# A change to a kernel

A Trainium2 kernel in raw Bass. Each change is traced through the code before it is run; then its result is given, and at the end why.

## The inputs

From the reference program:

~~~python
D_MODEL = 1024
BATCH = 1
SEQ = 512
DEPTH = 2
MEM_LEN = 256
EPS = 1e-6
ROPE_THETA = 500000.0
Q_BLOCK = 128
DIFF_HEADS = 8
DIFF_HEAD_DIM = 64
DIFF_V_DIM = 2 * DIFF_HEAD_DIM
DIFF_ROT_DIM = DIFF_HEAD_DIM // 4
DIFF_QK_WIDTH = DIFF_HEADS * 2 * DIFF_HEAD_DIM
DIFF_V_WIDTH = DIFF_HEADS * DIFF_V_DIM
DIFF_LAMBDA_STD = 0.1
MLA_HEADS = 8
MLA_Q_LORA = 512
MLA_KV_LORA = 256
MLA_NOPE_DIM = 64
MLA_ROPE_DIM = 32
MLA_V_DIM = 64
MLA_QK_DIM = MLA_NOPE_DIM + MLA_ROPE_DIM
MLA_V_WIDTH = MLA_HEADS * MLA_V_DIM
CROSS_HEADS = 4
CROSS_HEAD_DIM = 128
CROSS_WIDTH = CROSS_HEADS * CROSS_HEAD_DIM
N_BRANCHES = 3
FFN_HIDDEN = -(-8 * D_MODEL // (3 * 256)) * 256
IN_SIZES = (DIFF_QK_WIDTH, DIFF_QK_WIDTH, DIFF_V_WIDTH, MLA_Q_LORA, MLA_KV_LORA, MLA_ROPE_DIM, CROSS_WIDTH, N_BRANCHES * D_MODEL)
IN_COLS = sum(IN_SIZES)
IN_SPLIT_POINTS = tuple(sum(IN_SIZES[:j + 1]) for j in range(len(IN_SIZES) - 1))
kernel_name = "hybrid_diffattn_mla_memxattn_gated_trunk"
def setup_inputs(seed: int = 0) -> dict:
    key = jax.random.key(seed)
    ks = iter(jax.random.split(key, 32))
    def w(shape):
        return jax.random.normal(next(ks), shape, jnp.float32) * (shape[-2] ** -0.5)
    def gain(shape):
        return 1.0 + 0.02 * jax.random.normal(next(ks), shape, jnp.float32)
    x = jax.random.normal(next(ks), (BATCH, SEQ, D_MODEL), jnp.float32)
    mem = jax.random.normal(next(ks), (BATCH, MEM_LEN, D_MODEL), jnp.float32)
    offsets = jax.random.randint(next(ks), (BATCH, 1), 0, 1024, dtype=jnp.int32)
    positions = offsets + jnp.arange(SEQ, dtype=jnp.int32)[None, :]
    return {
        "x": x,
        "mem": mem,
        "positions": positions,
        "attn_norm_w": gain((DEPTH, D_MODEL)),
        "w_in": w((DEPTH, D_MODEL, IN_COLS)),
        "diff_lambda": DIFF_LAMBDA_STD * jax.random.normal(next(ks), (DEPTH, 4, DIFF_HEAD_DIM), jnp.float32),
        "diff_subln_w": gain((DEPTH, DIFF_V_DIM)),
        "w_o_diff": w((DEPTH, DIFF_V_WIDTH, D_MODEL)),
        "mla_q_norm_w": gain((DEPTH, MLA_Q_LORA)),
        "mla_w_uq": w((DEPTH, MLA_Q_LORA, MLA_HEADS * MLA_QK_DIM)),
        "mla_kv_norm_w": gain((DEPTH, MLA_KV_LORA)),
        "mla_w_ukv": w((DEPTH, MLA_KV_LORA, MLA_HEADS * (MLA_NOPE_DIM + MLA_V_DIM))),
        "w_o_mla": w((DEPTH, MLA_V_WIDTH, D_MODEL)),
        "mem_norm_w": gain((DEPTH, D_MODEL)),
        "w_mem_kv": w((DEPTH, D_MODEL, 2 * CROSS_WIDTH)),
        "w_o_cross": w((DEPTH, CROSS_WIDTH, D_MODEL)),
        "w_out": w((DEPTH, D_MODEL, D_MODEL)),
        "ffn_norm_w": gain((DEPTH, D_MODEL)),
        "w_gate_up": w((DEPTH, D_MODEL, 2 * FFN_HIDDEN)),
        "w_down": w((DEPTH, FFN_HIDDEN, D_MODEL)),
        "final_norm_w": gain((D_MODEL,)),
    }
def setup_inputs(seed=0):
    import zlib
    import numpy as np
    out = dict(_drawn_inputs(seed))
    spreads = {}
    factors = {'attn_norm_w': 2.793,
     'diff_subln_w': 4.478,
     'mla_q_norm_w': 8.0,
     'mla_kv_norm_w': 8.0,
     'mem_norm_w': 8.0,
     'ffn_norm_w': 2.901,
     'final_norm_w': 2.949}
    for name, (base, spread) in spreads.items():
        noise = np.random.default_rng([zlib.crc32(name.encode()), seed]).standard_normal(out[name].shape)
        drawn = base * np.exp(spread * noise) if base else spread * noise
        out[name] = __import__('jax').numpy.asarray(drawn.astype(out[name].dtype))
    for name, factor in factors.items():
        out[name] = (out[name] * factor).astype(out[name].dtype)
    return out
~~~

## The kernel

This version passes the check below. Parts that the changes do not touch are left out, as marked.

~~~python
import math
from contextlib import ExitStack
import numpy as np
import concourse.bass as bass
from concourse import mybir
F32 = mybir.dt.float32
F32R = mybir.dt.float32r
BF16 = mybir.dt.bfloat16
I32 = mybir.dt.int32
ACT = mybir.ActivationFunctionType
ALU = mybir.AluOpType
AX = mybir.AxisListType
P = 128
D = 1024
SEQ = 512
MEM = 256
DEPTH = 2
EPS = 1e-6
THETA = 500000.0
KD = D // P
NT = SEQ // P
NM = MEM // P
HEADS = 8
CROSS = 4
ROT_D, ROT_M = 16, 32
Q_LORA, KV_LORA = 512, 256
QT, KVT = Q_LORA // P, KV_LORA // P
FFN = 2816
FT = FFN // P
# ... lines 30 to 35 left out
LN_EXP = "natural_log_exp_and_others"
AHEAD = 3
CAUSAL = NT * (NT + 1) // 2 * P
G_ATTN, G_FFN, G_MEM, G_Q, G_KV, G_SUB, G_LAM, G_N = 0, 8, 16, 24, 28, 30, 31, 32
# ... lines 40 to 43 left out
class Tally:
    def __init__(self, sem, by, before=1, **stages):
        self.sem, self.by, self.start, total = sem, by, {}, 0
        for name, (per, steps) in stages.items():
            self.start[name] = (total, per)
            total += per * steps
        self.total, self.before = total, before
    def at(self, layer, stage, step=0, k=0):
        base, per = self.start[stage]
        return layer * self.total + step * per + (self.before + base + k)
    def index(self, layer, stage, step=0, k=0):
        base, per = self.start[stage]
        return layer * self.total + step * per + (base + k)
    def end(self, layers):
        return self.before + layers * self.total
def build_trunk(nc, x, mem, positions, attn_norm_w, w_in, diff_lambda, diff_subln_w, w_o_diff,
# ... lines 60 to 62 left out
    with ctx:
        def sem(name):
            return ctx.enter_context(nc.semaphore(name))
# ... lines 66 to 73 left out
        xT = here("xT", [P, KD, SEQ])
        h_hi = here("h_hi", [P, KD, SEQ], F32R)
        h_lo = here("h_lo", [P, KD, SEQ], F32R)
        raw = [here(f"raw{s}", [P, KD * P]) for s in range(2)]
        w_hi = [here(f"w_hi{s}", [P, KD * P], F32R) for s in range(4)]
        w_lo = [here(f"w_lo{s}", [P, KD * P], F32R) for s in range(4)]
        tables_d = here("tables_d", [P, 2, SEQ])
# ... lines 81 to 86 left out
        gains = here("gains", [P, P])
# ... lines 88 to 95 left out
        x_sum = here("x_sum", [P, SEQ])
        rstd_x = nc.alloc_sbuf_tensor_at("rstd_x", [P, SEQ], F32, offset=x_sum_at)
        square = here("square", [P, SEQ])
# ... lines 99 to 101 left out
        def at(name, offset, shape, dt=F32):
            return nc.alloc_sbuf_tensor_at(name, shape, dt, offset=base + offset)
        KB = 1024
        outs = at("outs", 0, [P, 16, SEQ])
        outs_lo = at("outs_lo", 0, [P, 16, SEQ], F32R)
        mem_hi = at("mem_hi", 0, [P, KD, MEM], F32R)
        mem_lo = at("mem_lo", 8 * KB, [P, KD, MEM], F32R)
        ckv_raw = at("ckv_raw", 0, [P, KVT, SEQ])
# ... lines 110 to 116 stand in the diff
        ckv_lo = at("ckv_lo", 52 * KB, [P, KVT, SEQ], F32R)
        T = 56 * KB
        p_a = at("p_a", T, [P, CAUSAL])
        p_b = at("p_b", T + 5 * KB, [P, CAUSAL])
        pt_hi = at("pt_hi", T + 10 * KB, [P, CAUSAL], F32R)
        pt_lo = at("pt_lo", T + 15 * KB, [P, CAUSAL], F32R)
        v_hi = at("v_hi", T + 20 * KB, [P, NT, P], F32R)
        v_lo = at("v_lo", T + 22 * KB, [P, NT, P], F32R)
        mv_hi = at("mv_hi", T + 24 * KB, [P, NT, P], F32R)
# ... lines 126 to 135 left out
        pair = at("pair", T + 42 * KB, [P, 2, SEQ])
# ... lines 137 to 141 left out
        hid_hi = at("hid_hi", 0, [P, FT, SEQ], F32R)
        hid_lo = at("hid_lo", 44 * KB, [P, FT, SEQ], F32R)
        sig_f = at("sig_f", 88 * KB, [P, 2, SEQ])
        gated = at("gated", 92 * KB, [P, SEQ])
        hid = at("hid", 94 * KB, [P, 2, SEQ])
# ... lines 147 to 153 stand in the diff
        lam_sum = at("lam_sum", 36 * KB, [P, DEPTH * 2])
        lam_exp = at("lam_exp", 36 * KB + 64, [P, DEPTH * 2])
        mem_ss = at("mem_ss", 36 * KB + 128, [P, NM])
        mem_rstd = at("mem_rstd", 36 * KB + 192, [P, NM])
        pos_i = at("pos_i", 36 * KB + 256, [P, NT], I32)
        pos_f = at("pos_f", 36 * KB + 320, [P, NT])
        freq = at("freq", 36 * KB + 384, [P, 24])
        ang = at("ang", 37 * KB, [P, NT, 24])
        turns = at("turns", 38 * KB, [P, NT, 24])
# ... lines 163 to 166 left out
        rope_t = at("rope_t", 44 * KB, [P, 4, NT, P])
        mem_sq = at("mem_sq", 52 * KB, [P, D])
# ... lines 169 to 173 left out
        flip = [bank("flip0"), bank("flip1")]
        att = bank("att")
        ssq = score[2]
        raw_full = [sem("raw_full0"), sem("raw_full1")]
        SLOTS = dict(C=(4, CROSS), A=(4, 1), B=(4, HEADS), E=(20, 2), F=(4, 2), G=(4, FT // 2), H=(8, 4))
        slot_hi = Tally(sem("slot_hi"), "act", **SLOTS)
# ... lines 180 to 196 left out
        xq_copied = Tally(sem("xq_copied"), "ve", C=(1, CROSS))
        v_copied = Tally(sem("v_copied"), "ve", B=(1, HEADS))
        gate_out = Tally(sem("gate_out"), "ve", E=(12, 2))
        mla_ready = Tally(sem("mla_ready"), "ve", A=(1, 1), B=(2, HEADS))
        diff_ready = Tally(sem("diff_ready"), "ve", B=(2, HEADS))
        SSQ = dict(N1=(1, 1), A=(2, 1), B=(1, HEADS), N2=(1, 1))
        ssq_full = Tally(sem("ssq_full"), "pe", **SSQ)
        ssq_read = Tally(sem("ssq_read"), "act", **SSQ)
        rms_ready = Tally(sem("rms_ready"), "act", **SSQ)
        SQ = dict(C=(1, CROSS), F=(4, 2), H=(2, 4))
        tile_ready = Tally(sem("tile_ready"), "ve", **SQ)
        sq_done = Tally(sem("sq_done"), "act", KD + 1, **SQ)
        sq_added = Tally(sem("sq_added"), "ve", KD + 1, **SQ)
        ckv_copied = Tally(sem("ckv_copied"), "ve", A=(2, 1))
        ckv_squared = Tally(sem("ckv_squared"), "act", A=(2, 1))
        a_squared = Tally(sem("a_squared"), "act", B=(1, HEADS))
        NORM = dict(A=(QT + KVT, 1), F=(4, 2), H=(2, 4))
        pair_ready = Tally(sem("pair_ready"), "ve", KD + 1, **NORM)
# ... lines 215 to 221 stand in the diff
        outs_split = Tally(sem("outs_split"), "ve", E=(16, 1))
        sig_ready = Tally(sem("sig_ready"), "act", E=(12, 2))
        od_used = Tally(sem("od_used"), "ve", E=(4, 2))
        om_used = Tally(sem("om_used"), "ve", E=(4, 2))
# ... lines 226 to 229 left out
        HID = dict(G=(2, FT // 2))
        gate_read = Tally(sem("gate_read"), "ve", **HID)
        silu_sig = Tally(sem("silu_sig"), "act", **HID)
        gate_used = Tally(sem("gate_used"), "ve", **HID)
        hid_ready = Tally(sem("hid_ready"), "ve", **HID)
# ... lines 235 to 251 stand in the diff
            vec_step,
        ]
        def start_counts(engine, by):
            for t in tallies:
                if t.by == by:
                    engine.sem_inc(t.sem, 1)
# ... lines 258 to 279 stand in the diff
                for col, src in parts:
                    n, width = src.shape[1], src.shape[2]
                    sp.dma_start(raw[s % 2][:, col:col + n * width].rearrange("p (k n) -> p k n", k=n),
                                 src).then_inc(raw_full[s % 2], 16)
# ... lines 284 to 328 left out
                            slot(l, "H", jj, 4 * e + c, (0, tiles(w_down, l, k, k + 3, jj * (2 * P) + e * P)),
                                 (3 * P, tiles(w_down, l, k + 3, k + n, jj * (2 * P) + e * P)))
                            k += n
            for s in range(AHEAD + 1):
                sp.wait_ge(slot_lo.sem, slot_lo.end(DEPTH) + s - 1)
# ... lines 334 to 341 left out
        def _(pool):
# ... lines 343 to 382 left out
        def _(pe):
# ... lines 384 to 425 left out
            def causal_flip(l, h, n, part):
# ... lines 427 to 429 left out
                fills = ((0,), (1,)) if part == 0 else ((2, 3),)
# ... lines 431 to 464 left out
            def head(l, h, n):
                if n is not None:
                    project_v(l, n)
                pe.wait_ge(diff_ready.sem, diff_ready.at(l, "B", h, 2))
                causal_scores(l, h, 1, qT, kT, slice(0, 64))
                causal_flip(l, h, 0, 0)
                if n is not None:
                    pe.wait_ge(ssq_read.sem, ssq_read.at(l, "B", h))
# ... lines 473 to 488 left out
                pe.wait_ge(diff_ready.sem, diff_ready.at(l, "B", h + 1 if n is None else n, 0 if n is None else 1))
                mm(proj[1][:, :], ones[:, :], a_sq[:, :], start=True, stop=True).then_inc(ssq_full.sem, 1)
            def cross_scores(l, i):
                pe.wait_ge(kv_copied.sem, kv_copied.at(l, "C", i, 2))
                pe.wait_ge(xq_copied.sem, xq_copied.at(l, "C", i, 1))
# ... lines 494 to 505 left out
            def cross_attend(l, i):
                pe.wait_ge(flip_read.sem, flip_read.at(l, "C", i, 4))
                pe.wait_ge(att_read.sem, att_read.at(l, "C", i))
                product([(att[:, :], v_hi[:, j, :], v_lo[:, j, :], pt_hi[:, j * SEQ:(j + 1) * SEQ], pt_lo[:, j * SEQ:(j + 1) * SEQ])
                         for j in range(NM)]).then_inc(att_full.sem, 1)
            def flip_memory(l, i):
                pe.wait_ge(kv_copied.sem, kv_copied.at(l, "C", i, 2))
                for j in range(NM):
                    b = flip_bank(l, "C", i, j)
                    nc.tensor.transpose(b[:, 0:P], vT[:, j * P:(j + 1) * P], ident[:, :]).then_inc(flip_full.sem, 1)
            def project_xq(l, i, before=None):
                unit(l, "C", i, 0, 0, (kv_copied, kv_copied.at(l, "C", i)), KD, h_rhs, before=before).then_inc(slot_done.sem, 1)
            def project_mem(l, i, s, b, free):
                unit(l, "C", i, s, b, free, KD, lambda k: (mem_hi[:, k, :], mem_lo[:, k, :]), cols=MEM).then_inc(slot_done.sem, 1)
# ... lines 520 to 542 stand in the diff
                sum_squares(l, "N1", 0, x_sum[:, :])
                pe.wait_ge(memh_lo.sem, memh_lo.at(l, "N1", 0, KD))
                project_mem(l, 0, 1, 1, (tile_ready, tile_ready.at(l, "C")))
                project_mem(l, 0, 2, 0, (xq_copied, xq_copied.at(l, "C", 0, 1)))
# ... lines 547 to 560 left out
                pe.wait_ge(sq_added.sem, sq_added.at(l, "F"))
                sum_squares(l, "A", 0, q_sum[:, :])
                cross_flip(l, i)
                unit(l, "A", 0, 1, 1, (tile_ready, tile_ready.at(l, "C", CROSS)), KD, h_rhs).then_inc(slot_done.sem, 1)
                cross_attend(l, i)
                unit(l, "A", 0, 2, 0, (ckv_copied, ckv_copied.at(l, "A", 0, 1)), 4, h_rhs, width=96, stop=False).then_inc(slot_done.sem, 1)
# ... lines 567 to 569 left out
                pe.wait_ge(mla_ready.sem, mla_ready.at(l, "B", 0))
# ... lines 571 to 574 left out
                pe.wait_ge(ssq_read.sem, ssq_read.at(l, "B", 0))
# ... lines 576 to 582 left out
                with pe.Fori(0, 2) as jj:
                    for e in range(4):
                        s = 5 * e
                        unit(l, "E", jj, s, 0, (om_used, om_used.at(l, "E", jj, e)), KD, h_rhs).then_inc(slot_done.sem, 1)
                        if e == 0:
                            pe.wait_ge(ssq_read.sem, ssq_read.at(l, "B", HEADS))
                        unit(l, "E", jj, s + 1, 1, (oc_used, oc_used.at(l, "E", jj, e)), KD, h_rhs).then_inc(slot_done.sem, 1)
                        unit(l, "E", jj, s + 2, 0, (gate_out, gate_out.at(l, "E", jj, 3 * e + 1)), KD, h_rhs).then_inc(slot_done.sem, 1)
# ... lines 591 to 609 left out
                unit(l, "G", 0, 0, 0, (tile_ready, tile_ready.at(l, "F", 1, 3)), KD, h_rhs,
                     before=lambda k: pe.wait_ge(pair_lo.sem, pair_lo.at(l, "F", 0, k + 1))).then_inc(slot_done.sem, 1)
                pe.wait_ge(sq_added.sem, sq_added.at(l, "H"))
                sum_squares(l, "N2", 0, x_sum[:, :])
                unit(l, "G", 0, 1, 1, (tile_ready, tile_ready.at(l, "H")), KD, h_rhs).then_inc(slot_done.sem, 1)
                def gate_up(t, e):
                    unit(l, "G", t, 2 * e, 0, (gate_read, gate_read.at(l, "G", t, e)), KD, h_rhs).then_inc(slot_done.sem, 1)
                    unit(l, "G", t, 2 * e + 1, 1, (hid_ready, hid_ready.at(l, "G", t, e)), KD, h_rhs).then_inc(slot_done.sem, 1)
# ... lines 618 to 626 left out
                                pe.wait_ge(gate_read.sem, gate_read.at(l, "G", FT // 2))
                            if e == 0:
                                pe.wait_ge(hid_split.sem, hid_split.at(l, "G", 0, k + n))
                            unit(l, "H", jj, 4 * e + c, e, (tile_ready, tile_ready.at(l, "H", jj, e - 1)) if c == 0 else None, n, lambda q, k=k: (hid_hi[:, k + q, :], hid_lo[:, k + q, :]),
                                 start=c == 0, stop=c == 3).then_inc(slot_done.sem, 1)
# ... lines 632 to 645 left out
        def _(act):
            sc = nc.scalar
            start_counts(act, "act")
            def copy(out, in_):
                return sc.activation(out, in_, ACT.Copy)
# ... lines 651 to 656 left out
            def exps(l, stage, step, n, k, p, scale):
                _, bias, total, _ = stat[k]
                act.wait_ge(bias_ready.sem, bias_ready.at(l, stage, step, n + 1))
                for t in range(NT):
# ... lines 661 to 665 left out
                    sc.activation(dst, src, ACT.Exp, bias=bias[:, t:t + 1], scale=scale,
                                  accum_out=total[:, t:t + 1]).then_inc(exp_done.sem, 1)
# ... lines 668 to 684 left out
            def squares(l, stage, step, k, src):
                act.wait_ge(tile_ready.sem, tile_ready.at(l, stage, step, k + 1))
                act.wait_ge(sq_added.sem, sq_added.at(l, stage, step, k))
                scale = (Q_LORA if stage == "C" else D) ** -0.5
                sc.activation(square[:, :], src, ACT.Square, scale=scale).then_inc(sq_done.sem, 1)
            def rms(l, stage, step, k, sums=ssq, r=rstd):
                act.wait_ge(ssq_full.sem, ssq_full.at(l, stage, step, k + 1))
                sc.activation(r[:, :], sums[:, :], ACT.Ln, bias=eps[:, 0:1]).then_inc(ssq_read.sem, 1)
                act.wait_ge(ssq_read.sem, ssq_read.at(l, stage, step, k + 1))
                sc.activation(r[:, :], r[:, :], ACT.Exp, scale=-0.5).then_inc(rms_ready.sem, 1)
            def pair_high(l, stage, k, dst, step=0):
                act.wait_ge(pair_ready.sem, pair_ready.at(l, stage, step, k + 1))
                copy(dst, pair[:, k % 2, :]).then_inc(pair_hi.sem, 1)
            def head(l, h, n, e):
# ... lines 699 to 716 left out
                copy(o, att[64:128, :]).then_inc(att_read.sem, 1)
# ... lines 718 to 722 left out
                act.wait_ge(ssq_full.sem, ssq_full.at(l, "B", h))
                sc.activation(a_sq[:, :], att[:, :], ACT.Square, scale=float(P) ** -0.5).then_inc(a_squared.sem, 1)
# ... lines 725 to 733 left out
            def cross_high(l, i):
                act.wait_ge(att_full.sem, att_full.at(l, "C", i))
                for j in range(NM):
                    flip_high(l, "C", i, 2 + j, pt_hi[:, j * SEQ:(j + 1) * SEQ], flip[j][:, :])
            def memory_high(l, i):
                act.wait_ge(att_full.sem, att_full.at(l, "C", i))
                for j in range(NM):
                    flip_high(l, "C", i, j, v_hi[:, j, :], flip[j][:, 0:P])
# ... lines 742 to 791 stand in the diff
                memory_high(l, 0)
                with act.Fori(0, CROSS - 1) as i:
                    cross_step(l, i)
                    split_ahead(l, "C", i + 1, 0)
                    cross_high(l, i)
                    split_ahead(l, "C", i + 1, 1)
                    out_cross(l, i + 1, 1, 1, kT[:, 0:MEM], MEM)
                    split_ahead(l, "C", i + 1, 2)
                    out_cross(l, i + 1, 2, 0, vT[:, 0:MEM], MEM)
# ... lines 801 to 806 left out
                for j in range(KVT):
                    act.wait_ge(ckv_copied.sem, ckv_copied.at(l, "A", 0, j + 1))
                    sc.activation(ckv_sq[:, j, :], ckv_raw[:, j, :], ACT.Square, scale=float(KV_LORA) ** -0.5).then_inc(ckv_squared.sem, 1)
# ... lines 810 to 835 left out
                for k in range(16):
                    copy(outs_hi[:, k, :], outs[:, k, :]).then_inc(outs_split_hi.sem, 1)
                with act.Fori(0, 2) as jj:
                    for e in range(4):
                        for g in range(3):
# ... lines 841 to 843 left out
                            act.wait_ge(gate_out.sem, gate_out.at(l, "E", jj, 3 * e + g + 1))
                            sc.activation(sig[:, g, :], sig[:, g, :], ACT.Sigmoid).then_inc(sig_ready.sem, 1)
# ... lines 846 to 850 left out
                        copy(mix_hi[:, bass.ds(jj * 4 + e, 1), :].rearrange("p a n -> p (a n)"), mix[:, :]).then_inc(mix_split_hi.sem, 1)
# ... lines 852 to 862 left out
                def gate_up(t):
                    for e in range(2):
                        if e:
                            split_ahead(l, "G", t, 2)
                        act.wait_ge(gate_read.sem, gate_read.at(l, "G", t, e + 1))
                        act.wait_ge(gate_used.sem, gate_used.at(l, "G", t))
                        sc.activation(sig_f[:, e, :], gate_n[:, :], ACT.Sigmoid).then_inc(silu_sig.sem, 1)
                        split_ahead(l, "G", t, 2 * e + 1)
                        act.wait_ge(hid_ready.sem, hid_ready.at(l, "G", t, e + 1))
                        copy(hid_hi[:, bass.ds(t * 2 + e, 1), :].rearrange("p a n -> p (a n)"), hid[:, e, :]).then_inc(hid_split_hi.sem, 1)
                    split_ahead(l, "G", t, 4)
                gate_up(0)
# ... lines 875 to 880 stand in the diff
                            if e or c:
                                split_ahead(l, "H", jj, 4 * e + c)
                        if e:
                            split_ahead(l, "H", jj, 8)
                        squares(l, "H", jj, e, xT[:, bass.ds(jj * 2 + e, 1), :].rearrange("p a n -> p (a n)"))
                        pair_high(l, "H", e, h_hi[:, bass.ds(jj * 2 + e, 1), :].rearrange("p a n -> p (a n)"), jj)
            act.wait_ge(ssq_full.sem, ssq_full.end(DEPTH) + 1)
            sc.activation(rstd[:, :], ssq[:, :], ACT.Ln, bias=eps[:, 0:1]).then_inc(ssq_read.sem, 1)
            act.wait_ge(ssq_read.sem, ssq_read.end(DEPTH) + 1)
            sc.activation(rstd[:, :], rstd[:, :], ACT.Exp, scale=-0.5).then_inc(rms_ready.sem, 1)
            for n in range(1, 2 * NT, 2):
                act.wait_ge(y_flipped, n + 1)
                act.wait_ge(y_copied, n)
                copy(y_out[:, n // 2, 512:1024], flip[1][:, :]).then_inc(y_copied, 1)
        @block.vector
        def _(ve):
# ... lines 897 to 901 left out
            def end(stage):
                assert state["n"] == vec_step.start[stage][1], (stage, state["n"])
# ... lines 904 to 917 left out
            def maxima(l, stage, step, n, k, scale):
                top, bias, _, _ = stat[k]
# ... lines 920 to 929 left out
                v.tensor_scalar(bias[:, :], top[:, :], -scale, None, ALU.mult).then_inc(bias_ready.sem, 1)
            def invert(l, stage, step, n, k):
                _, _, total, inv = stat[k]
# ... lines 933 to 939 left out
            def flip_low(l, stage, step, k, dst, src, hi):
                ve.wait_ge(flip_hi.sem, flip_hi.at(l, stage, step, k + 1))
                v.tensor_tensor(dst, src, hi.bitcast(F32), ALU.subtract).then_inc(flip_read.sem, 1)
# ... lines 943 to 985 left out
            def head(l, h, n):
# ... lines 987 to 1013 left out
                ve.wait_ge(rms_ready.sem, rms_ready.at(l, "B", h, 1))
                v.scalar_tensor_tensor(one(outs, h), att[:, :], gl[:, G_SUB:G_SUB + 1], rstd[:, :], ALU.mult, ALU.mult).then_inc(att_read.sem, 1)
                end("B" if n is not None else "L")
            def cross_prob(l, i):
                maxima(l, "C", i, 0, "m", CROSS_SCALE)
                invert(l, "C", i, 0, "m")
                normalise(p_a, stat["m"][3], lambda t: t * MEM, lambda t: MEM).then_inc(prob_ready.sem, 1)
# ... lines 1021 to 1030 left out
            def out_xq(l, i):
                ve.wait_ge(slot_done.sem, slot_done.at(l, "C", i, 1))
                v.tensor_tensor(qT[:, :], proj[0][:, :], rstd_x[:, :], ALU.mult).then_inc(xq_copied.sem, 1)
            def out_v(l, h):
                ve.wait_ge(slot_done.sem, slot_done.at(l, "B", h, 1))
                v.tensor_tensor(vT[:, :], proj[0][:, :], rstd_x[:, :], ALU.mult).then_inc(v_copied.sem, 1)
            def out_cq(l, i):
                ve.wait_ge(slot_done.sem, slot_done.at(l, "C", i, 4))
                v.tensor_tensor(one(cq_raw, i), proj[1][:, :], rstd_x[:, :], ALU.mult).then_inc(tile_ready.sem, 1)
                add_square(l, "C", i, 0, q_sum)
            def out_residual(l, stage, step, k, s, b, tile, gain=None):
                ve.wait_ge(slot_done.sem, slot_done.at(l, stage, step, s))
                v.tensor_tensor(one(xT, tile), one(xT, tile), proj[b][:, :], ALU.add).then_inc(tile_ready.sem, 1)
                if gain is not None:
                    ve.wait_ge(tile_ready.sem, tile_ready.at(l, stage, step, k + 1))
                    ve.wait_ge(pair_lo.sem, pair_lo.at(l, stage, step, k - 1))
                    v.tensor_scalar(pair[:, k % 2, :], one(xT, tile), gains[:, bass.ds(tile + gain, 1)], None, ALU.mult).then_inc(pair_ready.sem, 1)
                add_square(l, stage, step, k, x_sum)
                if gain is not None:
                    ve.wait_ge(pair_hi.sem, pair_hi.at(l, stage, step, k + 1))
                    v.tensor_tensor(one(h_lo, tile), pair[:, k % 2, :], one(h_hi, tile).bitcast(F32), ALU.subtract).then_inc(pair_lo.sem, 1)
            pre = [0]
            def now(ins):
                pre[0] += 1
                ins.then_inc(pre_chain, 1)
                ve.wait_ge(pre_chain, pre[0])
# ... lines 1057 to 1065 stand in the diff
            magic = 1.5 * 2 ** 23
            now(v.tensor_scalar(turns[:, :, :], ang[:, :, :], 1 / (2 * math.pi), magic, ALU.mult, ALU.add))
            now(v.tensor_scalar(turns[:, :, :], turns[:, :, :], -magic, None, ALU.add))
            c1 = 6.28125
            c2 = float(np.float32(math.floor((2 * math.pi - c1) * 2 ** 20) / 2 ** 20))
            c3 = 2 * math.pi - c1 - c2
            for c in (c1, c2, c3):
                now(v.scalar_tensor_tensor(ang[:, :, :], turns[:, :, :], -c, ang[:, :, :], ALU.mult, ALU.add))
            v.tensor_scalar(ang[:, :, :], ang[:, :, :], 3.1415925, -3.1415925, ALU.min, ALU.max).then_inc(pre_vec, 1)
            ve.wait_ge(in_lam, 16)
            pairs = lam_in[:, :, :, :].rearrange("p l (a b) d -> p (l a) b d", b=2)
            now(v.tensor_tensor(lam_prod[:, :, :], pairs[:, :, 0, :], pairs[:, :, 1, :], ALU.mult))
# ... lines 1078 to 1103 stand in the diff
            for c0, half, f0, kind in ((0, 8, 0, 0), (64, 8, 0, 0), (64, 16, 8, 2)):
                f = slice(f0, f0 + half)
                a, b = slice(c0, c0 + half), slice(c0 + half, c0 + 2 * half)
                v.tensor_copy(rope_t[:, kind, :, a], cos_t[:, :, f])
                v.tensor_copy(rope_t[:, kind, :, b], cos_t[:, :, f])
# ... lines 1109 to 1116 stand in the diff
                lam = gains[:, l * G_N + G_LAM:l * G_N + G_LAM + 1]
                now(v.tensor_tensor(lam, lam_exp[:, 2 * l + 1:2 * l + 2], lam_exp[:, 2 * l:2 * l + 1], ALU.subtract))
# ... lines 1119 to 1125 stand in the diff
                ve.wait_ge(gl_ready.sem, gl_ready.at(l, "N1", 0, 1))
                for k in range(KD):
                    ve.wait_ge(memh_hi.sem, memh_hi.at(l, "N1", 0, k + 1))
                    v.scalar_tensor_tensor(mem_lo[:, k, :], mem_n[:, k, :], gl[:, G_MEM + k:G_MEM + k + 1],
                                           mem_hi[:, k, :].bitcast(F32), ALU.mult, ALU.subtract).then_inc(memh_lo.sem, 1)
                rms(l, "N1", 0)
                newton(rstd_x)
# ... lines 1133 to 1139 stand in the diff
                memory_low(l, 0)
                with ve.Fori(0, CROSS - 1) as i:
                    begin(l, "C", i)
                    cross_prob(l, i)
# ... lines 1144 to 1154 left out
                def out_ckv(j):
                    ve.wait_ge(slot_done.sem, slot_done.at(l, "A", 0, j + 1))
                    v.tensor_tensor(ckv_raw[:, j, :], proj[j][:, :], rstd_x[:, :], ALU.mult).then_inc(ckv_copied.sem, 1)
# ... lines 1158 to 1165 left out
                v.tensor_tensor(mkT[64:96, :], mkT[64:96, :], rstd_x[64:96, :], ALU.mult).then_inc(mla_ready.sem, 1)
                ve.wait_ge(mla_ready.sem, mla_ready.at(l, "A", 0, 1))
# ... lines 1168 to 1184 left out
                for k in range(16):
                    ve.wait_ge(outs_split_hi.sem, outs_split_hi.at(l, "E", 0, k + 1))
                    v.tensor_tensor(outs_lo[:, k, :], outs[:, k, :], outs_hi[:, k, :].bitcast(F32), ALU.subtract).then_inc(outs_split.sem, 1)
# ... lines 1188 to 1222 left out
                        ve.wait_ge(slot_done.sem, slot_done.at(l, "G", t, 2 * e + 1))
                        ve.wait_ge(gate_used.sem, gate_used.at(l, "G", t, e))
                        v.tensor_tensor(gate_n[:, :], proj[0][:, :], rstd[:, :], ALU.mult).then_inc(gate_read.sem, 1)
                        ve.wait_ge(silu_sig.sem, silu_sig.at(l, "G", t, e + 1))
                        ve.wait_ge(hid_split.sem, hid_split.at(l, "G", t, e))
                        v.tensor_tensor(gated[:, :], gate_n[:, :], sig_f[:, e, :], ALU.mult).then_inc(gate_used.sem, 1)
                        ve.wait_ge(gate_used.sem, gate_used.at(l, "G", t, e + 1))
                        chain(v.tensor_tensor(gated[:, :], gated[:, :], rstd[:, :], ALU.mult))
                        ve.wait_ge(slot_done.sem, slot_done.at(l, "G", t, 2 * e + 2))
                        v.tensor_tensor(hid[:, e, :], proj[1][:, :], gated[:, :], ALU.mult).then_inc(hid_ready.sem, 1)
                        ve.wait_ge(hid_split_hi.sem, hid_split_hi.at(l, "G", t, e + 1))
# ... lines 1234 to 1250 left out
def kernel(**inputs):
# ... lines 1252 to 1258 left out
    for name in names:
        a = np.ascontiguousarray(inputs[name])
        arrays[f"in_{name}"] = a
        args.append(nc.dram_tensor(f"in_{name}", a.shape, mybir.dt.from_np(a.dtype), kind="ExternalInput").ap())
    args.append(nc.dram_tensor("out", (1, SEQ, D), F32, kind="ExternalOutput").ap())
    args.append(nc.dram_tensor("mem_scratch", (P, KD, MEM), F32, kind="Internal").ap())
    args.append(nc.dram_tensor("table_scratch", (P, 2, SEQ), F32, kind="Internal").ap())
# ... lines 1266 to 1268 left out
~~~

## The check

Each version is built for the chip and then run in the instruction-level simulator with its race detector on. The run must end, and the outputs must be finite and agree with the reference within bounds. A version can fail by a data race, a semaphore race, a deadlock, NaN or inf, wrong values, a read of memory that it has not written, or a refusal by the build. The simulator fills memory that was never written with NaN and refuses most reads of bytes that still belong to an earlier tile.

## Change 1, to the kernel above

~~~diff
--- before.py
+++ after.py
@@ -110,7 +110,7 @@
         ckv_sq = at("ckv_sq", 4 * KB, [P, KVT, SEQ])
         cq_raw = at("cq_raw", 16 * KB, [P, QT, SEQ])
         q_sum = nc.alloc_sbuf_tensor_at("q_sum", [P, SEQ], F32, offset=rstd_at)
-        mem_n = at("mem_n", 32 * KB, [P, KD, MEM])
+        mem_n = at("mem_n", 88 * KB, [P, KD, MEM])
         cq_hi = at("cq_hi", 32 * KB, [P, QT, SEQ], F32R)
         cq_lo = at("cq_lo", 40 * KB, [P, QT, SEQ], F32R)
         ckv_hi = at("ckv_hi", 48 * KB, [P, KVT, SEQ], F32R)
@@ -147,7 +147,6 @@
         gate_n = at("gate_n", 98 * KB, [P, SEQ])
         x_in = at("x_in", 0, [P, NT, D])
         mem_in = at("mem_in", 16 * KB, [P, NM, D])
-        mem_t = at("mem_t", 24 * KB, [P, KD, MEM])
         gain_rows = at("gain_rows", 32 * KB, [P, P])
         lam_in = at("lam_in", 33 * KB, [P, DEPTH, 4, 64])
         lam_prod = at("lam_prod", 35 * KB, [P, DEPTH * 2, 64])
@@ -215,7 +214,7 @@
         pair_hi = Tally(sem("pair_hi"), "act", KD + 1, **NORM)
         pair_lo = Tally(sem("pair_lo"), "ve", KD + 1, **NORM)
         gl_ready = Tally(sem("gl_ready"), "ve", N1=(1, 1))
-        mem_loaded = Tally(sem("mem_loaded"), "dma", 0, N1=(32, 1))
+        mem_loaded = Tally(sem("mem_loaded"), "act", H=(32, 1))
         memh_hi = Tally(sem("memh_hi"), "act", N1=(KD, 1))
         memh_lo = Tally(sem("memh_lo"), "ve", N1=(KD, 1))
         outs_split_hi = Tally(sem("outs_split_hi"), "act", E=(16, 1))
@@ -235,17 +234,18 @@
         hid_split_hi = Tally(sem("hid_split_hi"), "act", **HID)
         hid_split = Tally(sem("hid_split"), "ve", **HID)
         const_step, const_ready = sem("const_step"), sem("const_ready")
-        in_gain, in_x, in_mem, in_pos, in_lam = (sem(n) for n in ("in_gain", "in_x", "in_mem", "in_pos", "in_lam"))
+        in_gain, in_mem, in_pos, in_lam = (sem(n) for n in ("in_gain", "in_mem", "in_pos", "in_lam"))
+        in_x = [sem("in_x0"), sem("in_x1")]
         pre_full, pre_read, pre_act = sem("pre_full"), sem("pre_read"), sem("pre_act")
         pre_chain = sem("pre_chain")
-        pre_vec, mem_stored, mem_scaled, rope_ready = (sem(n) for n in ("pre_vec", "mem_stored", "mem_scaled", "rope_ready"))
+        pre_vec, mem_stored, mem_scaled, rope_ready, x_copied = (sem(n) for n in ("pre_vec", "mem_stored", "mem_scaled", "rope_ready", "x_copied"))
         y_ready, y_flipped, y_copied, stored = sem("y_ready"), sem("y_flipped"), sem("y_copied"), sem("stored")
         vec_step = Tally(sem("vec_step"), "ve", N1=(5, 1), C=(2, CROSS), A=(3, 1), P=(7, 1), B=(14, HEADS - 1), L=(7, 1),
                          E=(4, 2), N2=(4, 1), G=(2, FT // 2))
         tallies = [
             sq_done, sq_added, slot_hi, slot_done, mq_done, om_done, score_full, bias_ready,
             exp_done, prob_ready, flip_full, flip_hi, flip_read, att_full, att_read, kv_copied,
-            mla_ready, diff_ready, xq_copied, v_copied, gate_out, ssq_full, ssq_read, rms_ready, tile_ready, ckv_copied,
+            mla_ready, diff_ready, mem_loaded, xq_copied, v_copied, gate_out, ssq_full, ssq_read, rms_ready, tile_ready, ckv_copied,
             ckv_squared, a_squared, pair_ready, pair_hi, pair_lo, gl_ready, memh_hi, memh_lo,
             outs_split_hi, outs_split, sig_ready, od_used, om_used, oc_used, mix_ready,
             mix_split_hi, mix_split, gate_read, silu_sig, gate_used, hid_ready, hid_split_hi, hid_split,
@@ -258,22 +258,11 @@
         block = ctx.enter_context(nc.Block())
         @block.sync
         def _(sp):
-            for t in range(NT):
-                sp.dma_start(x_in[:, t, :], x[0, t * P:(t + 1) * P, :]).then_inc(in_x, 16)
-            for t in range(NM):
-                sp.dma_start(mem_in[:, t, :], mem[0, t * P:(t + 1) * P, :]).then_inc(in_mem, 16)
-            sp.wait_ge(const_ready, 1)
-            for l in range(DEPTH):
-                for row, w, n in ((G_ATTN, attn_norm_w, KD), (G_FFN, ffn_norm_w, KD), (G_MEM, mem_norm_w, KD),
-                                  (G_Q, mla_q_norm_w, QT), (G_KV, mla_kv_norm_w, KVT), (G_SUB, diff_subln_w, 1)):
-                    sp.dma_start(gain_rows[l * G_N + row:l * G_N + row + n, :],
-                                 w[l, :].rearrange("(k p) -> k p", p=P)).then_inc(in_gain, 16)
-            sp.dma_start(gain_rows[DEPTH * G_N:DEPTH * G_N + KD, :],
-                         final_norm_w.rearrange("(k p) -> k p", p=P)).then_inc(in_gain, 16)
-            sp.dma_start(pos_i[:, :], positions[0, :].rearrange("(t p) -> p t", p=P),
-                         allow_slow_non_contiguous=True).then_inc(in_pos, 16)
-            sp.dma_start(lam_in[:, :, :, :].rearrange("p l a d -> p (l a d)"),
-                         diff_lambda.rearrange("l a d -> (l a d)").partition_broadcast(P)).then_inc(in_lam, 16)
+            xv = x[0, :, :].rearrange("(t p) d -> p t d", p=P)
+            for half in range(2):
+                c = slice(half * (D // 2), (half + 1) * (D // 2))
+                sp.dma_start(x_in[:, :, c], xv[:, :, c]).then_inc(in_x[half], 16)
+            sp.dma_start(mem_in[:, :, :], mem[0, :, :].rearrange("(t p) d -> p t d", p=P)).then_inc(in_mem, 16)
             def slot(l, stage, step, s, *parts):
                 sp.wait_ge(slot_lo.sem, slot_lo.at(l, stage, step, s - 1))
                 assert len(parts) == 2
@@ -520,23 +509,26 @@
             def project_cq(l, i):
                 unit(l, "C", i, 3, 1, (kv_copied, kv_copied.at(l, "C", i, 1)), KD, h_rhs).then_inc(slot_done.sem, 1)
             fills = []
-            fills.append((lambda: pe.wait_ge(in_gain, 16 * (6 * DEPTH + 1)), [(0, gain_rows[:, :])]))
+            fills.append(((in_gain, 16 * (6 * DEPTH + 1)), [(0, gain_rows[:, :])], [(pre_read, 1)]))
             for k in range(KD):
-                fills.append((lambda: pe.wait_ge(in_x, 16 * NT), [(t, x_in[:, t, k * P:(k + 1) * P]) for t in range(NT)]))
+                fills.append(((in_x[k // (KD // 2)], 16), [(t, x_in[:, t, k * P:(k + 1) * P]) for t in range(NT)],
+                              [(pair_ready.sem, k + 2), (x_copied, k + 1)]))
+            for kind in range(4):
+                fills.append(((rope_ready, 1), [(t, rope_t[:, kind, t, :]) for t in range(NT)], [(pre_read, 2 + kind)]))
             for f in range(KD // 2):
-                fills.append((lambda: pe.wait_ge(mem_scaled, NM),
-                              [(2 * e + t, mem_in[:, t, (2 * f + e) * P:(2 * f + e + 1) * P]) for e in range(2) for t in range(NM)]))
-            for kind in range(4):
-                fills.append((lambda: pe.wait_ge(rope_ready, 1), [(t, rope_t[:, kind, t, :]) for t in range(NT)]))
+                fills.append(((mem_scaled, NM),
+                              [(2 * e + t, mem_in[:, t, (2 * f + e) * P:(2 * f + e + 1) * P]) for e in range(2) for t in range(NM)],
+                              [(pre_read, 6 + f)]))
             pe.wait_ge(const_ready, 2)
-            for n, (wait, blocks) in enumerate(fills):
-                wait()
+            for n, ((loaded, count), blocks, _) in enumerate(fills):
+                pe.wait_ge(loaded, count)
                 if n >= 2:
-                    pe.wait_ge(pre_read, n - 1)
+                    for reader, reads in fills[n - 2][2]:
+                        pe.wait_ge(reader, reads)
                 for c, src in blocks:
                     ins = nc.tensor.transpose(flip[n % 2][:, c * P:(c + 1) * P], src, ident[:, :])
                 ins.then_inc(pre_full, 1)
-            pe.wait_ge(pre_read, len(fills))
+            pe.wait_ge(pre_read, 5 + KD // 2)
             with pe.Fori(0, DEPTH) as l:
                 project_xq(l, 0, before=lambda k: pe.wait_ge(pair_lo.sem, pair_lo.at(l, "A", 0, k + 1 - KD)))
                 pe.wait_ge(sq_added.sem, sq_added.at(l, "C"))
@@ -742,50 +734,60 @@
             def out_cross(l, i, s, b, dst, cols):
                 act.wait_ge(slot_done.sem, slot_done.at(l, "C", i, s + 1))
                 copy(dst, proj[b][:, 0:cols]).then_inc(kv_copied.sem, 1)
+            act.dma_start(pos_i[:, :], positions[0, :].rearrange("(t p) -> p t", p=P),
+                          allow_slow_non_contiguous=True).then_inc(in_pos, 16)
+            act.dma_start(lam_in[:, :, :, :].rearrange("p l a d -> p (l a d)"),
+                          diff_lambda.rearrange("l a d -> (l a d)").partition_broadcast(P)).then_inc(in_lam, 16)
+            act.wait_ge(const_ready, 1)
+            for l in range(DEPTH):
+                for row, w, n in ((G_ATTN, attn_norm_w, KD), (G_FFN, ffn_norm_w, KD), (G_MEM, mem_norm_w, KD),
+                                  (G_Q, mla_q_norm_w, QT), (G_KV, mla_kv_norm_w, KVT), (G_SUB, diff_subln_w, 1)):
+                    act.dma_start(gain_rows[l * G_N + row:l * G_N + row + n, :],
+                                  w[l, :].rearrange("(k p) -> k p", p=P)).then_inc(in_gain, 16)
+            act.dma_start(gain_rows[DEPTH * G_N:DEPTH * G_N + KD, :],
+                          final_norm_w.rearrange("(k p) -> k p", p=P)).then_inc(in_gain, 16)
             act.wait_ge(const_ready, 2)
-            act.wait_ge(in_mem, 16 * NM)
-            for t in range(NM):
-                if t:
-                    act.wait_ge(pre_act, t)
-                sc.activation(mem_sq[:, :], mem_in[:, t, :], ACT.Square, scale=float(D) ** -0.5,
-                              accum_out=mem_ss[:, t:t + 1]).then_inc(pre_act, 1)
             act.wait_ge(pre_vec, 1)
             sc.activation(sin_t[:, :, :], ang[:, :, :], ACT.Sin)
             sc.activation(half_t[:, :, :], ang[:, :, :], ACT.Sin, scale=0.5).then_inc(pre_act, 1)
             act.wait_ge(pre_vec, 2)
             sc.preload_act_table_set(LN_EXP)
             sc.activation(lam_exp[:, :], lam_sum[:, :], ACT.Exp).then_inc(pre_act, 1)
+            def first_slot(s):
+                act.wait_ge(raw_full[s % 2], 32 * (s // 2 + 1))
+                copy(w_hi[s][:, :], raw[s % 2][:, :]).then_inc(slot_hi.sem, 1)
             for k in range(KD):
-                act.wait_ge(pre_read, k + 2)
+                act.wait_ge(pre_full, k + 2)
                 act.wait_ge(sq_added.sem, k + 1)
-                sc.activation(square[:, :], xT[:, k, :], ACT.Square, scale=float(D) ** -0.5).then_inc(sq_done.sem, 1)
+                sc.activation(square[:, :], flip[(1 + k) % 2][:, :], ACT.Square, scale=float(D) ** -0.5).then_inc(sq_done.sem, 1)
+                copy(xT[:, k, :], flip[(1 + k) % 2][:, :]).then_inc(x_copied, 1)
                 act.wait_ge(pair_ready.sem, k + 2)
                 copy(h_hi[:, k, :], pair[:, k % 2, :]).then_inc(pair_hi.sem, 1)
+            act.wait_ge(in_mem, 16)
+            for t in range(NM):
+                act.wait_ge(pre_act, 2 + t)
+                sc.activation(mem_sq[:, :], mem_in[:, t, :], ACT.Square, scale=float(D) ** -0.5,
+                              accum_out=mem_ss[:, t:t + 1]).then_inc(pre_act, 1)
             act.wait_ge(pre_act, NM + 2)
             sc.activation(mem_rstd[:, :], mem_ss[:, :], ACT.Ln, bias=eps[:, 0:1]).then_inc(pre_act, 1)
             act.wait_ge(pre_act, NM + 3)
             sc.activation(mem_rstd[:, :], mem_rstd[:, :], ACT.Exp, scale=-0.5).then_inc(pre_act, 1)
             for s in range(AHEAD + 1):
-                act.wait_ge(raw_full[s % 2], 32 * (s // 2 + 1))
-                copy(w_hi[s][:, :], raw[s % 2][:, :]).then_inc(slot_hi.sem, 1)
-            act.wait_ge(pre_read, 1 + KD + KD // 2)
-            act.dma_start(mem_scratch[:, :, :], mem_t[:, :, :]).then_inc(mem_stored, 16)
-            act.wait_ge(pre_read, 1 + KD + KD // 2 + 4)
+                first_slot(s)
+            act.wait_ge(pre_read, 5 + KD // 2)
+            act.dma_start(mem_scratch[:, :, :], mem_n[:, :, :]).then_inc(mem_stored, 16)
             act.dma_start(table_scratch[:, :, :], tables_d[:, :, :]).then_inc(mem_stored, 16)
             with act.Fori(0, DEPTH) as l:
-                act.wait_ge(mem_stored, 32)
                 act.wait_ge(slot_done.sem, slot_done.at(l, "C"))
-                act.dma_start(mem_n[:, :, :], mem_scratch[:, :, :]).then_inc(mem_loaded.sem, 16)
-                act.dma_start(tables_d[:, :, :], table_scratch[:, :, :]).then_inc(mem_loaded.sem, 16)
-                sc.preload_act_table_set(LN_EXP)
                 act.wait_ge(gl_ready.sem, gl_ready.at(l, "N1", 0, 1))
-                act.wait_ge(mem_loaded.sem, mem_loaded.at(l, "N1", 0, 32))
+                act.wait_ge(mem_loaded.sem, mem_loaded.at(l, "H"))
                 for k in range(KD):
                     sc.activation(mem_hi[:, k, :], mem_n[:, k, :], ACT.Copy, scale=gl[:, G_MEM + k:G_MEM + k + 1]).then_inc(memh_hi.sem, 1)
                 rms(l, "N1", 0, 0, r=rstd_x)
                 split_ahead(l, "C", 0, 1)
                 out_cross(l, 0, 1, 1, kT[:, 0:MEM], MEM)
                 split_ahead(l, "C", 0, 2)
+                act.wait_ge(mem_stored, 32)
                 out_cross(l, 0, 2, 0, vT[:, 0:MEM], MEM)
                 split_ahead(l, "C", 0, 3)
                 squares(l, "C", 0, 0, cq_raw[:, 0, :])
@@ -875,6 +877,9 @@
                 with act.Fori(0, FT // 2 - 1) as t:
                     gate_up(t + 1)
                 sc.preload_act_table_set(LN_EXP)
+                act.wait_ge(hid_split.sem, hid_split.at(l, "G", FT // 2))
+                act.dma_start(mem_n[:, :, :], mem_scratch[:, :, :]).then_inc(mem_loaded.sem, 16)
+                act.dma_start(tables_d[:, :, :], table_scratch[:, :, :]).then_inc(mem_loaded.sem, 16)
                 with act.Fori(0, 4) as jj:
                     for e in range(2):
                         for c in range(4):
@@ -1057,9 +1062,9 @@
             def fill(n, dst, cols=512):
                 ve.wait_ge(pre_full, n + 1)
                 v.tensor_copy(dst, flip[n % 2][:, 0:cols]).then_inc(pre_read, 1)
-            ve.wait_ge(const_ready, 2)
             ve.wait_ge(in_pos, 16)
             now(v.tensor_copy(pos_f[:, :], pos_i[:, :]))
+            ve.wait_ge(const_ready, 2)
             for t in range(NT):
                 ins = v.tensor_scalar(ang[:, t, :], freq[:, :], pos_f[:, t:t + 1], None, ALU.mult)
             now(ins)
@@ -1078,26 +1083,22 @@
             v.tensor_reduce(lam_sum[:, :], lam_prod[:, :, :], AX.X, ALU.add).then_inc(pre_vec, 1)
             ve.wait_ge(pre_full, 1)
             v.tensor_copy(gains[:, :], flip[0][:, 0:P]).then_inc(pre_read, 1)
+            ve.wait_ge(pre_read, 1)
+            def x_low(k):
+                ve.wait_ge(pair_hi.sem, k + 2)
+                v.tensor_tensor(h_lo[:, k, :], pair[:, k % 2, :], h_hi[:, k, :].bitcast(F32), ALU.subtract).then_inc(pair_lo.sem, 1)
+                ve.wait_ge(sq_done.sem, k + 2)
+                ve.wait_ge(sq_added.sem, k + 1)
+                v.tensor_tensor(x_sum[:, :], x_sum[:, :], square[:, :], ALU.add).then_inc(sq_added.sem, 1)
             for k in range(KD):
-                fill(1 + k, xT[:, k, :])
-                ve.wait_ge(pre_read, k + 2)
+                ve.wait_ge(pre_full, k + 2)
                 if k >= 2:
                     ve.wait_ge(pair_lo.sem, k)
-                v.tensor_scalar(pair[:, k % 2, :], xT[:, k, :], gains[:, k:k + 1], None, ALU.mult).then_inc(pair_ready.sem, 1)
+                v.tensor_scalar(pair[:, k % 2, :], flip[(1 + k) % 2][:, :], gains[:, k:k + 1], None, ALU.mult).then_inc(pair_ready.sem, 1)
                 if k:
-                    ve.wait_ge(sq_done.sem, k + 1)
-                    v.tensor_tensor(x_sum[:, :], x_sum[:, :], square[:, :], ALU.add).then_inc(sq_added.sem, 1)
-                    ve.wait_ge(sq_added.sem, k + 1)
-                ve.wait_ge(pair_hi.sem, k + 2)
-                v.tensor_tensor(h_lo[:, k, :], pair[:, k % 2, :], h_hi[:, k, :].bitcast(F32), ALU.subtract).then_inc(pair_lo.sem, 1)
-            ve.wait_ge(sq_done.sem, KD + 1)
-            v.tensor_tensor(x_sum[:, :], x_sum[:, :], square[:, :], ALU.add).then_inc(sq_added.sem, 1)
-            ve.wait_ge(pre_act, NM + 4)
-            for t in range(NM):
-                v.tensor_scalar(mem_in[:, t, :], mem_in[:, t, :], mem_rstd[:, t:t + 1], None, ALU.mult).then_inc(mem_scaled, 1)
-            for f in range(KD // 2):
-                fill(1 + KD + f, mem_t[:, 2 * f:2 * f + 2, :].rearrange("p k n -> p (k n)"))
-            ve.wait_ge(pre_act, NM + 1)
+                    x_low(k - 1)
+            x_low(KD - 1)
+            ve.wait_ge(pre_act, 1)
             now(v.tensor_tensor(cos_t[:, :, :], half_t[:, :, :], half_t[:, :, :], ALU.mult))
             v.tensor_scalar(neg_t[:, :, :], sin_t[:, :, :], -1.0, None, ALU.mult)
             now(v.tensor_scalar(cos_t[:, :, :], cos_t[:, :, :], -2.0, 1.0, ALU.mult, ALU.add))
@@ -1109,8 +1110,7 @@
                 v.tensor_copy(rope_t[:, kind + 1, :, a], neg_t[:, :, f])
                 ins = v.tensor_copy(rope_t[:, kind + 1, :, b], sin_t[:, :, f])
             ins.then_inc(rope_ready, 1)
-            ve.wait_ge(pre_act, NM + 2)
-            ve.wait_ge(pre_read, 1)
+            ve.wait_ge(pre_act, 2)
             for l in range(DEPTH):
                 lam_init = 0.8 - 0.6 * math.exp(-0.3 * l)
                 sub = gains[:, l * G_N + G_SUB:l * G_N + G_SUB + 1]
@@ -1119,7 +1119,12 @@
                 v.tensor_scalar(lam, lam, -lam_init, None, ALU.add)
                 now(v.tensor_scalar(sub, sub, 1.0 - lam_init, None, ALU.mult))
             for kind, t in enumerate((cos_d, sin_d, cos_m, sin_m)):
-                fill(1 + KD + KD // 2 + kind, t[:, :])
+                fill(1 + KD + kind, t[:, :])
+            ve.wait_ge(pre_act, NM + 4)
+            for t in range(NM):
+                v.tensor_scalar(mem_in[:, t, :], mem_in[:, t, :], mem_rstd[:, t:t + 1], None, ALU.mult).then_inc(mem_scaled, 1)
+            for f in range(KD // 2):
+                fill(1 + KD + 4 + f, mem_n[:, 2 * f:2 * f + 2, :].rearrange("p k n -> p (k n)"))
             with ve.Fori(0, DEPTH) as l:
                 begin(l, "N1")
                 v.tensor_copy(gl[:, :], gains[:, bass.ds(l * G_N, G_N)]).then_inc(gl_ready.sem, 1)
@@ -1133,7 +1138,8 @@
                 chain(v.memset(q_sum[:, :], 0.0))
                 end("N1")
                 out_xq(l, 0)
-                ve.wait_ge(mem_loaded.sem, mem_loaded.at(l, "N1", 0, 32))
+                ve.wait_ge(mem_loaded.sem, mem_loaded.at(l, "H"))
+                ve.wait_ge(mem_stored, 32)
                 v.tensor_tensor(cos_d, cos_d, rstd_x[:, :], ALU.mult)
                 v.tensor_tensor(sin_d, sin_d, rstd_x[:, :], ALU.mult)
                 out_cq(l, 0)
~~~

### Trace

1. The hunks, in order.
- `mem_n` moves from 32 KB to 88 KB, and `mem_t` goes.
- `mem_loaded` becomes an "act" tally, `H=(32, 1)`, and joins `tallies`.
- `in_x` becomes two semaphores, and `x_copied` is new.
- SP loads x in two column halves and mem in one DMA. The small loads move to the ACT queue.
- PE `fills` are reordered to gains, 8 of x, 4 of rope, 4 of mem, with reader lists.
- ACT gets new prologue squares and copies from `flip`, and mem squares come later. The reload leaves the layer head, and `mem_stored` is waited on later.
- A reload is added before stage H.
- Vector reads `pair` from `flip`, uses a lagged `x_low`, takes new `pre_act` counts, and fills `mem_n` last.
- The Vector layer head waits `mem_loaded.at(l, "H")` and `mem_stored` 32.

2. Prologue space.
- `mem_n` takes 8 * 256 * 4 = 8 KB, so 88 to 96 KB.
- `x_in` is 0 to 16, `mem_in` 16 to 24, `rope_t` 44 to 52, `mem_sq` 52 to 56, and `pair` 98 to 102 KB.
- No printed prologue buffer meets 88 to 96. Lines 126 to 135 place tiles between T+26 and T+46 and are left out.

3. Load counts.
- Each x half gives 16 on its own semaphore. Fill k waits `in_x[k // 4]` at 16; k=3 ends at column 512, inside half 0, and k=4 starts half 1.
- mem gives 16, and ACT waits 16.
- Gains take 6*2+1 = 13 DMAs, 208 in all, and PE waits 208.
- The `const_ready` 1 wait moved with the gain loads. Vector's `pos_f` needs only `in_pos`; `freq` is read after `const_ready` 2.

4. PE fills against readers.
- n=2 (x k=1) rewrites flip0 after `pre_read` 1.
- n=3 rewrites flip1 after `pair_ready` 2 and `x_copied` 1, both raised by k=0's readers. `pair_ready` starts at 1, so k gives k+2.
- n=6 waits on k=3: 5 and 4.
- n=10 waits on k=7: 9 and 8.
- n=11 waits `pre_read` 2, the gains plus kind 0. n=15 waits 6, and n=16 waits 7.
- The end value is 1+4+4 = 9 = `5 + KD // 2`.
- The ACT square's flip read carries only `sq_done`, but the copy behind it on ACT carries `x_copied`. The Trainium skill's PSUM page gives ACT a strict FIFO queue, so the read precedes that copy's read.

5. Can the x loop deadlock?
- k=0: Vector writes pair[0], then goes to k=1 and writes pair[1], then `x_low(0)` waits `pair_hi` 2 and `sq_done` 2. ACT k=0 raises both, and its `sq_added` wait asks only for 1, the start count.
- ACT k=1 waits `sq_added` 2, from `x_low(0)`. Vector's k=1 write needs only `pre_full` 3, and PE n=2 needs only gains read.
- k=4: Vector needs `pair_lo` 4, given by `x_low(2)`, which ran in trip 3. PE n=5 needs k=2's readers, ACT trip 2 among them.
- The last, `x_low(7)`, waits 9 and 9, and ACT gives both. `sq_added` ends at 9 = KD+1.
- The cycle does not form.

6. Do ACT and Vector read one flip bank together? The skill's PSUM page counts reads against reads as a collision.
- For k>=1, ACT waits `sq_added.sem, k + 1`, raised by `x_low(k-1)`. Vector issues that after its own flip read of trip k, and its add waits on `sq_added` k. The reads are ordered by Vector's in-order queue.
- ACT's copy k then runs while Vector may read k+1, in the other bank.
- For k=0, `act.wait_ge(sq_added.sem, 1)` is met at once, and both engines wait `pre_full` 2. The square and copy of flip[1] and the `tensor_scalar` from flip[1] are unordered.
- No printed line closes this. It is read against read, so no value depends on it in the simulator; whether the checker reports two reads is not shown. It stays open as a possible bank conflict.

7. `pre_act`.
- Sin gives 1 and lam exp 2. The mem squares wait 2 and 3 and give 3 and 4.
- Ln waits 4 and gives 5; Exp waits 5 and gives 6.
- Vector waits 1 for `half_t`, 2 for `lam_exp`, and 6 before scaling `mem_in`. All agree.
- `rope_ready` precedes fills 9 to 12, and Vector's `fill(1 + KD + kind)` uses the same n. `fill(13 + f)` matches PE's 13 to 16, as `mem_scaled` reaches 2.

8. Who has written `xT` before a residual uses it? ACT copies all eight tiles. Vector's later wait on `pre_act` 6 comes from ACT instructions queued behind those copies, so it covers them.

9. `mem_loaded`.
- The start count gives 1. At layer 0 `at` = 1, so both waits pass and `mem_n` holds the prologue fill. ACT waited `pre_read` 9 before, and Vector's read of `mem_n` waits on ACT's `memh_hi`.
- At layer 1 `at` = 33 = 1 + 16 + 16, the full count of both DMAs, so no partial sum of two DMAs in flight can meet it.
- The skill's DMA page asks that a DMA semaphore be 0 at first use and be waited at multiples of 16. This one starts at 1. Arithmetic in the waits allows for that, and the one engine increment is ordered before the first DMA. Whether anything enforces zero is not shown.

10. Layer 0's store of `mem_n` and `tables_d` against overwrites.
- Vector waits `mem_stored` 32 before `cos_d, cos_d, rstd_x`.
- ACT waits 32 before writing `vT`.
- Earlier writers are `out_xq` into `qT` and `out_cross` into `kT`; their addresses are left out, so overlap with 88 KB cannot be settled.
- Reads of `mem_n` by `mem_hi` and `mem_lo` end before `vT`: PE's `project_mem` waits `memh_lo` at KD, and ACT waits that slot.

11. Layer 1's reload.
- It is issued after `hid_split.at(l, "G", FT // 2)`, 22 of 22 steps. `sig_f` (88), `gated` (92) and `hid` (94 to 98) have had their last read by then, since Vector's last subtraction of `hid` raises that count after the others.
- H reads `hid_hi` 0 to 44, `hid_lo` 44 to 88 and `pair` from 98. None touches 88 to 96.
- `tables_d` was last used in stage B.
- `mem_scratch` is complete: ACT waited `mem_stored` 32 in layer 0.
- Layer 1 issues the reload too, and no printed line waits for 65. `y_out`'s address is left out.

12. `mem_hi` in layer 1 lies in old `hid_hi`. The kept `slot_done.at(l, "C")` covers PE's stage H reads. `x_in` in layer 0 is covered by `pre_read` 9, which follows all PE transposes.

13. Table sets. The preload at the layer head is gone, but `LN_EXP` is loaded before H and before the prologue squares. N1 and H use Copy, Square, Ln and Exp, so the set at the back edge matches the one at entry.

14. Weighing. Counts, values and initial writes close. Left are the k=0 shared read of flip[1], which is possible only as a read-read bank conflict, and unseen addresses near 88 KB. The riskiest new access is the reload of `mem_n` over `sig_f`, `gated` and `hid`, closed by `act.wait_ge(hid_split.sem, hid_split.at(l, "G", FT // 2))`. The forecast is a pass, with a data race as the main alternative.

Verdict before the run: it passes the check (chance of passing: 66 in 100).

### Result

The version failed with a data race.

~~~text
PsumBankConflict: PSUM bank conflict (core 0): Activation READ(flip1) and the earlier DVE READ(flip1) both use PSUM bank 6, partitions 0-31, and nothing orders them: the earlier instruction is DVE instruction #15 and engine Activation is only synchronized with DVE instructions through #13.
Prior Instruction I-5901 : DVE TensorScalarPtr wait:S[pre_full]>=2 out=[dt.float32@pair_121_set:[[1024, 128], [1, 512]]] in=[dt.float32@flip1_set:[[512, 128], [1, 512]], dt.float32@gains_69_set:[[128, 128], [1, 1]]] op0=AluOpType.mult reverse0=False op1=AluOpType.bypass reverse1=False apply_transpose=False is_tensor_scalar_addr=False is_scalar_tensor_tensor=False is_tensor_tensor_scan=False negate_second_output=False  update:S[pair_ready]++1
Current Instruction I-4165 : ACT Activation wait:S[sq_added]>=1 out=[dt.float32@square_89_set:[[512, 128], [1, 512]]] in=[dt.float32@flip1_set:[[512, 128], [1, 512]], 0, 0.03125, 0] func=ActivationFunctionType.Square  update:S[sq_done]++1
~~~

## Trying a fix

Step 6 found it: at k=0 `sq_added>=1` is a start count, so the `Square` READ(flip1) is unordered with the DVE read that raises `pair_ready`. ACT's existing `pair_ready.sem, k + 2` wait supplies the missing order once it stands before the first `flip` read.

~~~diff
--- before.py
+++ after.py
@@ -759,8 +759,8 @@
             for k in range(KD):
                 act.wait_ge(pre_full, k + 2)
+                act.wait_ge(pair_ready.sem, k + 2)
                 act.wait_ge(sq_added.sem, k + 1)
                 sc.activation(square[:, :], flip[(1 + k) % 2][:, :], ACT.Square, scale=float(D) ** -0.5).then_inc(sq_done.sem, 1)
                 copy(xT[:, k, :], flip[(1 + k) % 2][:, :]).then_inc(x_copied, 1)
-                act.wait_ge(pair_ready.sem, k + 2)
                 copy(h_hi[:, k, :], pair[:, k % 2, :]).then_inc(pair_hi.sem, 1)
             act.wait_ge(in_mem, 16)
~~~

Vector's flip read of trip k raises `pair_ready` to k+2, so both ACT reads now follow it. No cycle forms: that Vector instruction comes before `x_low(k - 1)` and needs only ACT results through trip k-2. No count changes. The remaining risk is a fault that the first one hid: left-out addresses meeting `mem_n` at 88 to 96 KB, or the last reload, on which no printed line waits. A pass is more likely. Chance of passing: 80 in 100.

The patched version failed with a semaphore race.

~~~text
SemaphoreRace: The program ends on core 0 but no engine of the core is ordered after these semaphore increments. Wait for each on core 0 before the program ends (a plain Pool drain also waits for Pool's own DMAs):
  semaphore $135 mem_loaded: Activation (I-5693) (incremented it to 49), Activation (I-5694) (incremented it to 65)
~~~

### A second try, on top of the first

The first try's cause held: its bank conflict is gone, and a fault that it hid now shows. `mem_loaded` starts at 1 and each layer's two reloads before stage H add 32: 33 after layer 0, then 49 and 65 after layer 1, the two values named. The waits use `mem_loaded.at(l, "H")`, which is 1 and 33, so only a third layer head would wait for 65. The change set this off by moving the reload from the layer head, where a full-count wait followed it, to the layer's end. A repair can supply one wait for 65, which covers both DMAs. `mem_loaded.end(DEPTH)` is 1 + 2 * 32 = 65. ACT's tail is the place: there, before the last `rms_ready`, the wait also stands ahead of the output work that likely depends on that norm.

~~~diff
--- before.py
+++ after.py
@@ -890,4 +890,5 @@
                         squares(l, "H", jj, e, xT[:, bass.ds(jj * 2 + e, 1), :].rearrange("p a n -> p (a n)"))
                         pair_high(l, "H", e, h_hi[:, bass.ds(jj * 2 + e, 1), :].rearrange("p a n -> p (a n)"), jj)
+            act.wait_ge(mem_loaded.sem, mem_loaded.end(DEPTH))
             act.wait_ge(ssq_full.sem, ssq_full.end(DEPTH) + 1)
             sc.activation(rstd[:, :], ssq[:, :], ACT.Ln, bias=eps[:, 0:1]).then_inc(ssq_read.sem, 1)
~~~

ACT issues both layer 1 reloads itself before this wait, and they depend on nothing later, so 65 is reached and no cycle forms. The full count orders both increments before the program's end. The message lists no other semaphore, and `mem_stored` is already waited at 32. What could remain is a wrong value, if a left-out buffer overlaps `mem_n` in a way the detector accepts. That is unlikely. Chance of passing: 92 in 100.

The patched version passed the check.

The runs confirm both faults: the bank conflict went with the first patch, the semaphore race with the second; the patched version was not run on a chip. The patch cures them. The moved wait rules out the overlap of the two k=0 reads, which is the fault itself, and adds no order for k>=1, where `sq_added` already set it. For the second fault, a wait for 65 at Vector's tail would likely also do. That output work depends on ACT's last norm rests on left-out lines.

## Why change 1 failed

The deciding rule is on the Trainium skill's PSUM page: two engines that access one bank and quadrant at the same time collide, reads against reads included. Before the change only Vector's `fill(1 + k, xT[:, k, :])` read the x fills in `flip`, and ACT squared `xT` after `pre_read` k+2. On a chip (not run) the page gives status 1004 and mostly wrong data for colliding readers, so overlap would harm.

The second fault has its own rule: every DMA's increment must be ordered before some engine's progress by the time the program ends.

The trace in hindsight. Step 6 reached the exact pair and then discounted it. It quoted the PSUM page's rule on reads against reads, yet went on: "It is read against read, so no value depends on it in the simulator". Whether the two reads overlap in time, or change a value, does not matter to a check on ordering.

Step 14 ranked a pass above an access pair that no line orders. It also called the reload of `mem_n` the riskiest new access for what it overwrites, which a wait closes.

Step 11 saw the reload's real fault, "Layer 1 issues the reload too, and no printed line waits for 65", and drew nothing from it; step 14 then wrote that counts close. The closure for k>=1 in step 6 holds. So do the end values in steps 4 and 7, `pre_read` 9 and `pre_act` 6, and the 22 steps of `hid_split` in step 11.

To carry over. When a change lets a second engine read a PSUM bank directly, check that a semaphore orders the two readers in the first trip, where start counts may already meet the wait. Two unordered reads by different engines of one bank and quadrant are a bank conflict. When a change moves a DMA from a loop's head to its end, check that something waits for the last trip's count.
